# Splitting the start-up loads of x and the constants over two DMA queues, and dividing the final output accumulation, add and store into five parts

A Trainium2 kernel in raw Bass, reviewed for correctness before it was run.

## The reference

~~~python
import math
import jax, jax.numpy as jnp
from jax import lax
import numpy as np
D_MODEL = 1024
BATCH = 1
SEQ = 256
DEPTH = 1
HEAD_DIM = 64
NSA_HEADS = 8
NSA_GROUPS = 2
NSA_HPG = NSA_HEADS // NSA_GROUPS
CMP_LEN = 32
CMP_STRIDE = 16
CMP_HIDDEN = 256
SEL_BLOCK = 64
SEL_TOPN = 16
WINDOW = 512
SB_HEADS = 8
Q_BLOCK = 128
ROPE_THETA = 10000.0
PEER_HEADS = 8
PEER_NKEYS = 128
PEER_N_EXPERTS = PEER_NKEYS * PEER_NKEYS
PEER_QDIM = 256
PEER_TOPK = 16
PEER_CHUNK = 128
EPS = 1e-6
NEG = -1e30
NSA_W = NSA_HEADS * HEAD_DIM
KV_W = NSA_GROUPS * HEAD_DIM
SB_W = SB_HEADS * HEAD_DIM
IN_WIDTH = NSA_W + 6 * KV_W + 3 * NSA_HEADS + 3 * SB_W + 2 * D_MODEL
kernel_name = "hybrid_nsa_stickbreaking_peer_block"
def rms_norm(x, g):
    xf = x.astype(jnp.float32)
    return xf * lax.rsqrt(jnp.mean(xf * xf, axis=-1, keepdims=True) + EPS) * g.astype(jnp.float32)
def rope(x, pos):
    half = HEAD_DIM // 2
    freqs = ROPE_THETA ** (-jnp.arange(half, dtype=jnp.float32) / half)
    ang = pos.astype(jnp.float32)[:, None] * freqs[None, :]
    cos, sin = jnp.cos(ang), jnp.sin(ang)
    x1, x2 = x[..., :half], x[..., half:]
    return jnp.concatenate([x1 * cos - x2 * sin, x2 * cos + x1 * sin], axis=-1)
def compress(tok, pos_emb, w1, w2):
    s = tok.shape[2]
    nc = (s - CMP_LEN) // CMP_STRIDE + 1
    idx = jnp.arange(nc)[:, None] * CMP_STRIDE + jnp.arange(CMP_LEN)[None, :]
    blocks = tok[:, :, idx] + pos_emb.astype(jnp.float32)
    flat = blocks.reshape(blocks.shape[0], blocks.shape[1], nc, CMP_LEN * HEAD_DIM)
    return jax.nn.gelu(flat @ w1) @ w2
def token_mixers(xn, w_in, q_norm_g, k_norm_g, cmp_pos_k, cmp_pos_v, cmp_k_w1, cmp_k_w2,
                 cmp_v_w1, cmp_v_w2, w_branch_nsa, w_branch_sb, w_out):
    b, s, _ = xn.shape
    scale = 1.0 / math.sqrt(HEAD_DIM)
    pos = jnp.arange(s)
    proj = xn @ w_in
    c0 = NSA_W
    c1 = c0 + 6 * KV_W
    c2 = c1 + 3 * NSA_HEADS
    c3 = c2 + 3 * SB_W
    q_n, kv_n, g_n, qkv_sb, br_g = jnp.split(proj, [c0, c1, c2, c3], axis=-1)
    q = q_n.reshape(b, s, NSA_GROUPS, NSA_HPG, HEAD_DIM).transpose(0, 2, 3, 1, 4)
    q = rope(rms_norm(q, q_norm_g), pos)
    kv = kv_n.reshape(b, s, 6, NSA_GROUPS, HEAD_DIM).transpose(2, 0, 3, 1, 4)
    k_c, v_c, k_s, v_s, k_w, v_w = kv[0], kv[1], kv[2], kv[3], kv[4], kv[5]
    nc = (s - CMP_LEN) // CMP_STRIDE + 1
    cmp_end = jnp.arange(nc) * CMP_STRIDE + CMP_LEN - 1
    kc = rope(rms_norm(compress(k_c, cmp_pos_k, cmp_k_w1, cmp_k_w2), k_norm_g[0]), cmp_end)
    vc = compress(v_c, cmp_pos_v, cmp_v_w1, cmp_v_w2)
    k_s = rope(rms_norm(k_s, k_norm_g[1]), pos)
    k_w = rope(rms_norm(k_w, k_norm_g[2]), pos)
    ns = s // SEL_BLOCK
    n_sel = min(SEL_TOPN, ns)
    ks_blocks = k_s.reshape(b, NSA_GROUPS, ns, SEL_BLOCK, HEAD_DIM)
    vs_blocks = v_s.reshape(b, NSA_GROUPS, ns, SEL_BLOCK, HEAD_DIM)
    pad = ((0, 0), (0, 0), (WINDOW, 0), (0, 0))
    kw_pad = jnp.pad(k_w, pad)
    vw_pad = jnp.pad(v_w, pad)
    g_nsa = jax.nn.sigmoid(g_n.reshape(b, s, 3, NSA_GROUPS, NSA_HPG).transpose(2, 0, 3, 4, 1))
    c_start = jnp.arange(nc) * CMP_STRIDE
    j_start = jnp.arange(ns) * SEL_BLOCK
    overlap = jnp.clip(jnp.minimum(c_start[:, None] + CMP_LEN, j_start[None, :] + SEL_BLOCK)
                       - jnp.maximum(c_start[:, None], j_start[None, :]), 0).astype(jnp.float32) / CMP_LEN
    bi = jnp.arange(b)[:, None, None, None]
    gi = jnp.arange(NSA_GROUPS)[None, :, None, None]
    blk = jnp.arange(ns)
    sb = qkv_sb.reshape(b, s, 3, SB_HEADS, HEAD_DIM).transpose(2, 0, 3, 1, 4)
    q_sb, k_sb, v_sb = sb[0], sb[1], sb[2]
    def block_fn(bidx):
        t0 = bidx * Q_BLOCK
        t = t0 + jnp.arange(Q_BLOCK)
        qb = lax.dynamic_slice_in_dim(q, t0, Q_BLOCK, axis=3)
        sc = jnp.einsum('bghtd,bgcd->bghtc', qb, kc) * scale
        cmask = cmp_end[None, :] <= t[:, None]
        has_c = (t >= CMP_LEN - 1).astype(jnp.float32)[:, None]
        pc = jax.nn.softmax(jnp.where(cmask, sc, NEG), axis=-1) * has_c
        o_cmp = jnp.einsum('bghtc,bgcd->bghtd', pc, vc)
        imp = jnp.einsum('bghtc,cj->bgtj', pc, overlap)
        cur = t // SEL_BLOCK
        forced = (blk[None, :] == 0) | (blk[None, :] == cur[:, None]) | (blk[None, :] == cur[:, None] - 1)
        valid = blk[None, :] * SEL_BLOCK <= t[:, None]
        score = jnp.where(forced, 1e4, jnp.where(valid, imp, -1e4))
        _, sel = lax.top_k(score, n_sel)
        ks_g = ks_blocks[bi, gi, sel]
        vs_g = vs_blocks[bi, gi, sel]
        ss = jnp.einsum('bghtd,bgtnld->bghtnl', qb, ks_g) * scale
        spos = sel[..., None] * SEL_BLOCK + jnp.arange(SEL_BLOCK)
        smask = spos <= t[None, None, :, None, None]
        ps = jax.nn.softmax(jnp.where(smask[:, :, None], ss, NEG), axis=(-2, -1))
        o_sel = jnp.einsum('bghtnl,bgtnld->bghtd', ps, vs_g)
        kwb = lax.dynamic_slice_in_dim(kw_pad, t0, WINDOW + Q_BLOCK, axis=2)
        vwb = lax.dynamic_slice_in_dim(vw_pad, t0, WINDOW + Q_BLOCK, axis=2)
        wpos = t0 - WINDOW + jnp.arange(WINDOW + Q_BLOCK)
        wmask = (wpos[None, :] >= 0) & (wpos[None, :] <= t[:, None]) & (wpos[None, :] > t[:, None] - WINDOW)
        sw = jnp.einsum('bghtd,bgkd->bghtk', qb, kwb) * scale
        pw = jax.nn.softmax(jnp.where(wmask, sw, NEG), axis=-1)
        o_win = jnp.einsum('bghtk,bgkd->bghtd', pw, vwb)
        gb = lax.dynamic_slice_in_dim(g_nsa, t0, Q_BLOCK, axis=4)[..., None]
        o_nsa = gb[0] * o_cmp + gb[1] * o_sel + gb[2] * o_win
        qsb = lax.dynamic_slice_in_dim(q_sb, t0, Q_BLOCK, axis=2)
        z = jnp.einsum('bhtd,bhsd->bhts', qsb, k_sb) * scale
        m = pos[None, :] < t[:, None]
        l1m = jnp.where(m, jax.nn.log_sigmoid(-z), 0.0)
        after = lax.cumsum(l1m, axis=3, reverse=True) - l1m
        a_w = jnp.where(m, jnp.exp(jax.nn.log_sigmoid(z) + after), 0.0)
        o_sb = jnp.einsum('bhts,bhsd->bhtd', a_w, v_sb)
        return o_nsa, o_sb
    o_nsa_all, o_sb_all = lax.map(block_fn, jnp.arange(s // Q_BLOCK))
    o_nsa = o_nsa_all.transpose(1, 0, 4, 2, 3, 5).reshape(b, s, NSA_W)
    o_sb = o_sb_all.transpose(1, 0, 3, 2, 4).reshape(b, s, SB_W)
    gate_a, gate_b = jnp.split(jax.nn.sigmoid(br_g), 2, axis=-1)
    merged = gate_a * (o_nsa @ w_branch_nsa) + gate_b * (o_sb @ w_branch_sb)
    return merged @ w_out
def peer(xn, wq, subkeys, u, v):
    d = xn.shape[-1]
    tokens = xn.reshape(-1, PEER_CHUNK, d)
    def chunk_fn(xc):
        q = (xc @ wq).reshape(PEER_CHUNK, PEER_HEADS, 2, PEER_QDIM // 2)
        sc = jnp.einsum('thpd,pkd->thpk', q, subkeys)
        sv, si = lax.top_k(sc, PEER_TOPK)
        cand = sv[:, :, 0, :, None] + sv[:, :, 1, None, :]
        cv, ci = lax.top_k(cand.reshape(PEER_CHUNK, PEER_HEADS, PEER_TOPK * PEER_TOPK), PEER_TOPK)
        i1 = jnp.take_along_axis(si[:, :, 0], ci // PEER_TOPK, axis=-1)
        i2 = jnp.take_along_axis(si[:, :, 1], ci % PEER_TOPK, axis=-1)
        e = i1 * PEER_NKEYS + i2
        g = jax.nn.softmax(cv.astype(jnp.float32), axis=-1)
        act = jax.nn.gelu(jnp.einsum('td,thkd->thk', xc, u[e]))
        return jnp.einsum('thk,thkd->td', g * act, v[e])
    return lax.map(chunk_fn, tokens).reshape(xn.shape)
def setup_inputs(seed: int = 0) -> dict:
    key = jax.random.key(seed)
    ks = jax.random.split(key, 20)
    f = jnp.float32
    nrm = lambda k, shape, sc: jax.random.normal(k, shape, f) * sc
    L = DEPTH
    return {
        "x": nrm(ks[0], (BATCH, SEQ, D_MODEL), 1.0),
        "norm1_g": 1.0 + nrm(ks[1], (L, D_MODEL), 0.02),
        "w_in": nrm(ks[2], (L, D_MODEL, IN_WIDTH), D_MODEL ** -0.5),
        "q_norm_g": 1.0 + nrm(ks[3], (L, HEAD_DIM), 0.02),
        "k_norm_g": 1.0 + nrm(ks[4], (L, 3, HEAD_DIM), 0.02),
        "cmp_pos_k": nrm(ks[5], (L, CMP_LEN, HEAD_DIM), 0.1),
        "cmp_pos_v": nrm(ks[6], (L, CMP_LEN, HEAD_DIM), 0.1),
        "cmp_k_w1": nrm(ks[7], (L, CMP_LEN * HEAD_DIM, CMP_HIDDEN), (CMP_LEN * HEAD_DIM) ** -0.5),
        "cmp_k_w2": nrm(ks[8], (L, CMP_HIDDEN, HEAD_DIM), CMP_HIDDEN ** -0.5),
        "cmp_v_w1": nrm(ks[9], (L, CMP_LEN * HEAD_DIM, CMP_HIDDEN), (CMP_LEN * HEAD_DIM) ** -0.5),
        "cmp_v_w2": nrm(ks[10], (L, CMP_HIDDEN, HEAD_DIM), CMP_HIDDEN ** -0.5),
        "w_branch_nsa": nrm(ks[11], (L, NSA_W, D_MODEL), NSA_W ** -0.5),
        "w_branch_sb": nrm(ks[12], (L, SB_W, D_MODEL), SB_W ** -0.5),
        "w_out": nrm(ks[13], (L, D_MODEL, D_MODEL), D_MODEL ** -0.5),
        "norm2_g": 1.0 + nrm(ks[14], (L, D_MODEL), 0.02),
        "peer_w_query": nrm(ks[15], (L, D_MODEL, PEER_HEADS * PEER_QDIM), D_MODEL ** -0.5),
        "peer_subkeys": nrm(ks[16], (L, 2, PEER_NKEYS, PEER_QDIM // 2), (PEER_QDIM // 2) ** -0.5),
        "peer_u": nrm(ks[17], (L, PEER_N_EXPERTS, D_MODEL), D_MODEL ** -0.5),
        "peer_v": nrm(ks[18], (L, PEER_N_EXPERTS, D_MODEL), 0.5),
    }
def reference(x, norm1_g, w_in, q_norm_g, k_norm_g, cmp_pos_k, cmp_pos_v, cmp_k_w1, cmp_k_w2,
              cmp_v_w1, cmp_v_w2, w_branch_nsa, w_branch_sb, w_out, norm2_g, peer_w_query,
              peer_subkeys, peer_u, peer_v):
    h = x.astype(jnp.float32)
    for l in range(DEPTH):
        xn = rms_norm(h, norm1_g[l])
        h = h + token_mixers(xn, w_in[l], q_norm_g[l], k_norm_g[l], cmp_pos_k[l], cmp_pos_v[l],
                             cmp_k_w1[l], cmp_k_w2[l], cmp_v_w1[l], cmp_v_w2[l],
                             w_branch_nsa[l], w_branch_sb[l], w_out[l])
        hn = rms_norm(h, norm2_g[l])
        h = h + peer(hn, peer_w_query[l], peer_subkeys[l], peer_u[l], peer_v[l])
    return h.astype(x.dtype)
_drawn_inputs = setup_inputs
def setup_inputs(seed=0):
    import zlib
    import numpy as np
    out = dict(_drawn_inputs(seed))
    spreads = {}
    factors = {'q_norm_g': 4.612, 'k_norm_g': 5.526, 'cmp_pos_k': 2.995}
    for name, (base, spread) in spreads.items():
        noise = np.random.default_rng([zlib.crc32(name.encode()), seed]).standard_normal(out[name].shape)
        drawn = base * np.exp(spread * noise) if base else spread * noise
        out[name] = __import__('jax').numpy.asarray(drawn.astype(out[name].dtype))
    for name, factor in factors.items():
        out[name] = (out[name] * factor).astype(out[name].dtype)
    return out
~~~

## The kernel before

This version passed the check below.

Parts that the change does not touch are left out, as marked.

~~~python
from contextlib import ExitStack
import numpy as np
import concourse.bass as bass
from concourse import mybir
F32 = mybir.dt.float32
F32R = mybir.dt.float32r
U32 = mybir.dt.uint32
ALU = mybir.AluOpType
ACT = mybir.ActivationFunctionType
AXX = mybir.AxisListType.X
P = 128
D = 1024
T = 256
TB = T // P
KT = D // P
HD = 64
NH = 8
NG = 2
NC_ = (T - 32) // 16 + 1
CL = 32
CH = 256
TOPK = 16
NK = 128
NBLK = 128
EPS = 1e-6
NEG = -1e30
SCALE = 0.125
T_KC, T_VC = 0, 1
T_KV, T_Q = (2, 3, 4, 5), (10, 11, 12, 13)
T_W1 = (6, 7, 8, 9, 14, 15, 16, 17)
T_QSB, T_KSB = 18, 22
T_VSB = 26
T_GATE = 30
T_BR = 46
T_WQ = 62
N_PRE = 78
N_ALL = N_PRE + 2 * NBLK
RING = 4
SPLIT = 3
UNROLL = 12
WARM = 3
ROUTER = 62
GT = UNROLL // 2
MID = P // 2
FEW = P // NH
# ... lines 46 to 48 left out
NGRP = EDGE0 // 4
NGRP_V = FEW0 // 4
APART = 7
G_FEW, G_MID, G_EDGE, G_LATE = 0, FEW, FEW + MID, 2 * FEW + MID
G_ALL = G_LATE + P
HALF = NBLK // 2
GRING = 4
EARLY = 7
EXP_AT = (4, 18, 50)
PARAMS = dict(g2=8, qg=64, kgc=64, kgs=128, posk=16, posv=16, w2k=128, w2v=128, subk=256, gw=192)
CONSTS = dict(cos=128, sin=128, cosc=64, sinc=64, tri=128, ones=128, mask=384 + 2 * NC_, msb=384, hasc=1, fold=32)
KEPT = dict(ident=128, iota=128, iota16=16, g1=8, tok=1, cell=8)
def offsets(table):
    out, at = {}, 0
    for k, n in table.items():
        out[k] = (at, n)
        at += n
    return out, at
PAR, NPAR = offsets(PARAMS)
CST, NCST = offsets(CONSTS)
KEP, NKEP = offsets(KEPT)
def build(nc, x_d, wpre_d, u_d, v_d, par_d, cst_d, kep_d, out_d):
    with ExitStack() as ctx:
        def sb(name, shape, dt=F32):
            return ctx.enter_context(nc.sbuf_tensor(name, shape, dt))
        def sem(name):
            return ctx.enter_context(nc.semaphore(name))
        bank = [ctx.enter_context(nc.psum_tensor(f"bank{i}", [P, 512], F32)) for i in range(8)]
        u_bank = (bank[5], bank[3], bank[4])
        q_bank = [(bank[a], bank[b]) for a, b in ((1, 2), (4, 5), (1, 2), (4, 5), (1, 2), (0, 3), (4, 5), (1, 2))]
        big = sb("big", [P, NBLK * T])
        raw = sb("raw", [P, RING, 1024])
        hi = sb("hi", [P, SPLIT, 1024], F32R)
        lo = sb("lo", [P, SPLIT, 1024], F32R)
        x2 = sb("x2", [P, 8, 2, T], F32R)
        xhi, xlo = x2[:, :, 0, :], x2[:, :, 1, :]
        xlo_out = sb("xlo_out", [P, 2, T])
        auxh = sb("auxh", [P, SPLIT * T], F32R)
        auxl = sb("auxl", [P, SPLIT * T], F32R)
        kep = sb("kep", [P, NKEP])
        eT = sb("eT", [P, 3, P])
        gw2 = sb("gw2", [P, T, 2], F32R)
        same = sb("same", [P, 2, 4, HALF])
        oneA = sb("oneA", [P, 2, 4, 2, HALF], F32R)
        gsum = sb("gsum", [P, HALF, 4])
        oneB = sb("oneB", [P, 2, 4, P], F32R)
        chosen_w = sb("chosen_w", [P, 2 * P])
        chosen_at = sb("chosen_at", [P, P], U32)
        mid_at = sb("mid_at", [P, P], U32)
        gring = sb("gring", [P, GRING, G_ALL])
        edge_parts = sb("edge_parts", [P, GRING, P])
        few_parts, mid_parts = (x2[:, :, :, :].rearrange("p k w t -> p (k w t)")[:, y * GRING * P:(y + 1) * GRING * P].bitcast(
            F32).rearrange("p (z c) -> p z c", z=GRING) for y in range(2))
        gate_d = nc.dram_tensor("gate_d", (NBLK * P * P, 1), F32, kind="Internal").ap()
        mid_d = nc.dram_tensor("mid_d", (NBLK * P * P, 1), F32, kind="Internal").ap()
        mid_tiles = mid_d.rearrange("(e p t) o -> e p (t o)", e=NBLK, p=P)
        mid_rows = mid_d.rearrange("(z p c) o -> z p (c o)", z=16, p=P)
        few_d = nc.dram_tensor("few_d", (NBLK * P * P, 1), F32, kind="Internal").ap()
        few_tiles = few_d.rearrange("(e p t) o -> e p (t o)", e=NBLK, p=P)
        few_rows = few_d.rearrange("(z p c) o -> z p (c o)", z=16, p=P)
        edge_d = nc.dram_tensor("edge_d", (NBLK * P * P, 1), F32, kind="Internal").ap()
        edge_tiles = edge_d.rearrange("(e p t) o -> e p (t o)", e=NBLK, p=P)
        edge_rows = edge_d.rearrange("(z p c) o -> z p (c o)", z=16, p=P)
        gate_tiles = gate_d.rearrange("(e p t) o -> e p (t o)", e=NBLK, p=P)
        gate_rows = gate_d.rearrange("(z p c) o -> z p (c o)", z=16, p=P)
        flatA, flatB = (oneA[:, :, :, :, :].rearrange("p q t r k -> p (q t r k)"),
                        oneB[:, :, :, :].rearrange("p q t k -> p (q t k)"))
        flatG = gw2[:, :, :].rearrange("p t r -> p (t r)")
        tables = flatG[:, T:2 * T]
        edge_w, mid_w, few_w = (tables[:, a:a + n].bitcast(F32) for a, n in ((0, FEW), (32, MID), (160, FEW)))
        edge_at, mid_to, few_at = (tables[:, a:a + n].bitcast(U32) for a, n in ((16, FEW), (96, MID), (176, FEW)))
        ohi = [flat[:, z * T:(z + 1) * T] for flat, n in ((flatB, 4), (auxh, 3), (flatG, 1)) for z in range(n)]
        olo = [flat[:, z * T:(z + 1) * T] for flat, n in ((flatA, 4), (auxl, 3)) for z in range(n)] + [flatG[:, T:2 * T]]
        out_parts = ((0, 4, flatB, flatA), (4, 3, auxh[:, :], auxl[:, :]), (7, 1, flatG[:, 0:T], flatG[:, T:2 * T]))
        mixh, mixl = xhi[:, 0:2, :], xlo[:, 0:2, :]
        xq = [flat[:, 2 * z * T:2 * (z + 1) * T] for flat, n in ((flatB, 2), (flatA, 2), (auxh, 1), (auxl, 1), (flatG, 1))
              for z in range(n)]
        xqh = [two[:, 0:T] for two in xq] + [auxh[:, 2 * T:3 * T]]
        xql = [two[:, T:2 * T] for two in xq] + [auxl[:, 2 * T:3 * T]]
        gwh, gwl = (gw2[:, :, :].rearrange("p t r -> p (t r)")[:, z * 192:(z + 1) * 192] for z in range(2))
        out_parts_v = ((0, 0, 512), (0, 512, 512), (1, 0, 512), (1, 512, 512))
        at = [0]
        def carve(n, start=None):
            if start is not None:
                at[0] = start
            a = at[0]
            at[0] += n
            assert at[0] <= NBLK * T
            return big[:, a:a + n]
        h = carve(TB * D).rearrange("p (b d) -> p b d", b=TB)
        par = carve(NPAR)
        cst = carve(NCST)
        def pv(k):
            a, n = PAR[k]
            return par[:, a:a + n]
        def cv_(k):
            a, n = CST[k]
            return cst[:, a:a + n]
        ident = kep[:, KEP["ident"][0]:KEP["ident"][0] + P]
        iota = kep[:, KEP["iota"][0]:KEP["iota"][0] + P]
        iota16 = kep[:, KEP["iota16"][0]:KEP["iota16"][0] + 16]
        g1 = kep[:, KEP["g1"][0]:KEP["g1"][0] + 8]
        tok_at = kep[:, KEP["tok"][0]:KEP["tok"][0] + 1]
        cell_at = kep[:, KEP["cell"][0]:KEP["cell"][0] + NH]
        xs = carve(TB * D).rearrange("p (b d) -> p b d", b=TB)
        st = carve(64)
        eps = carve(1)
        gcq, gsq = (carve(128).rearrange("p (b d) -> p b d", b=2) for _ in range(2))
        gck, gsk = (carve(256).rearrange("p (b s d) -> p b s d", b=2, s=2) for _ in range(2))
        gcc, gsc = carve(64), carve(64)
        nrm_at = at[0]
        nrm_n, nrm_a, nrm_b, nrm_q, nrm_c = carve(512), carve(512), carve(512), carve(512), carve(128)
        qrot = carve(1024).rearrange("p (b c) -> p b c", b=2)
        krdup = carve(1024).rearrange("p (b s c) -> p b s c", b=2, s=4)
        kcd = carve(256)
        vsw = carve(512).rearrange("p (b c) -> p b c", b=2)
        vcs = carve(128)
        qT = carve(1024).rearrange("p (a t) -> p a t", a=4)
        kT = carve(1024).rearrange("p (a t) -> p a t", a=4)
        kcT = carve(32).rearrange("p (g c) -> p g c", g=2)
        qsbT = carve(1024).rearrange("p (a t) -> p a t", a=4)
        ksbT = carve(1024).rearrange("p (a t) -> p a t", a=4)
        vsb = carve(1024).rearrange("p (b c) -> p b c", b=2)
        ghid = carve(120)
        zeros = carve(2 * CH)
        hidn = zeros[0:30, :]
        gsig = carve(48)
        gexpT = carve(T)[0:24, :]
        ggate = carve(48).rearrange("p (h c) -> p h c", c=6)
        sm = [z.rearrange("p (i c) -> p i c", i=2)
              for z in (carve(2 * 828), xs.rearrange("p b d -> p (b d)")[:, 0:2 * 828])]
        att = carve(4 * 32).rearrange("p (q i c) -> p q i c", q=2, i=2)
        pT = (carve(1024), qrot.rearrange("p b c -> p (b c)"))
        stick_x, stick_l = (carve(768).rearrange("p (i c) -> p i c", i=2) for _ in range(2))
        stick_p, stick_m = (big[:, nrm_at + 768 * z:nrm_at + 768 * (z + 1)].rearrange("p (i c) -> p i c", i=2)
                            for z in range(2))
        stick_a = krdup.rearrange("p b s c -> p (b s c)")[:, 0:768].rearrange("p (i c) -> p i c", i=2)
        z_bank = (bank[2], bank[1])
        gates_at = at[0]
        gates = carve(4096).rearrange("p (a t) -> p a t", a=16)
        stok = big[:, gates_at:gates_at + 962]
        hparts = gates[:, 4:6, :]
        oT = carve(2048).rearrange("p (a t) -> p a t", a=8)
        mrg = carve(2 * 768).rearrange("p (q c) -> p q c", q=2)
        rB = qrot[:, 0, 0:T]
        xn = krdup.rearrange("p b s c -> p (b s c)")[:, 0:2 * T].rearrange("p (q t) -> p q t", q=2)
        qst = cst[:, 0:1024].rearrange("p (q c) -> p q c", q=2)
        w1 = carve(8 * 1024, start=24576).rearrange("p (n c) -> p n c", n=8)
        sc = carve(4096, start=23040)
        tkv, tki = carve(512), carve(512)
        cval = carve(256)
        caf, cbf = carve(256), carve(256)
        i1f, i2f = carve(256), carve(256)
        gwt = carve(256)
        stg2 = [carve(256) for _ in range(2)]
        stg = [carve(256) for _ in range(4)]
        eqt = [[carve(256) for _ in range(2)] for _ in range(2)]
        key_at = tki.bitcast(U32)
        pair_row, pair_col = caf.bitcast(U32), cbf.bitcast(U32)
        smx = carve(32)
        rs2 = carve(2)
        assert at[0] <= (NBLK - 1) * T
        nought = carve(T, start=(NBLK - 1) * T)
        loaded = [sem(f"tile_loaded{i}") for i in range(RING)]
        par_in = sem("par_in")
        cst_in = sem("cst_in")
        x0_in = [sem(f"x0_in{f}") for f in range(2)]
        x1_in = [sem(f"x1_in{f}") for f in range(2)]
        w1_in = [sem(f"w1_in{z}") for z in range(8)]
        kep_in = sem("kep_in")
        gate_in = [sem(f"gate_in{z}") for z in range(GRING)]
        scattered = sem("scattered")
        mid_scattered = sem("mid_scattered")
        few_scattered = sem("few_scattered")
        edge_scattered = sem("edge_scattered")
        hi_done = sem("hi_done")
        lo_done = sem("lo_done")
        tile_used = sem("tile_used")
        dve_step = sem("dve_step")
        act_step = sem("act_step")
        N = {}
        def S(name):
            if name not in N:
                N[name] = sem(name)
            return N[name]
        def is_split(n):
            return n not in T_W1
        def splits(n):
            return n - sum(w < n for w in T_W1)
        def slot(n):
            return splits(n) % SPLIT
        def slot_user(n):
            m = n - 1
            while not is_split(m) or splits(m) > splits(n) - SPLIT:
                m -= 1
            return m
        def branch_tile(i):
            return T_BR + max(2 * i - 1, 0)
        def out_tile(i):
            return T_BR + min(2 * i + 2, 15)
        def mix_splits(i):
            first = branch_tile(i) + SPLIT
            return range(first, first + (1 if i == 0 else 3 if i == 7 else 2))
        def each_tile(eng, count, body):
            steps = count // UNROLL
            if steps > 1:
                with eng.Fori(0, steps) as i:
                    for j in range(UNROLL):
                        body(i, j)
                for j in range(count - steps * UNROLL):
                    body(steps, j)
            else:
                for j in range(count):
                    body(0, j)
        block = ctx.enter_context(nc.Block())
        @block.sync
        def _(sp):
            for f in range(2):
                c = slice(f * 512, (f + 1) * 512)
                sp.dma_start(h[:, 0, c], x_d[0:P, c]).then_inc(x0_in[f], 16)
            for f in range(2):
                c = slice(f * 512, (f + 1) * 512)
                sp.dma_start(h[:, 1, c], x_d[P:2 * P, c]).then_inc(x1_in[f], 16)
            def load(slot, src):
                sp.dma_start(raw[:, slot, :], src).then_inc(loaded[slot], 16)
            load(0, wpre_d[0])
            load(1, wpre_d[1])
            sp.dma_start(par, par_d).then_inc(par_in, 16)
            load(2, wpre_d[2])
            sp.dma_start(cst, cst_d).then_inc(cst_in, 16)
            load(3, wpre_d[3])
            w1_between = {5: (0, 1), 10: (2,), 11: (3,), 12: (4, 5), 13: (6, 7)}
            for n in range(RING, T_QSB + RING):
                if is_split(n):
                    sp.wait_ge(lo_done, splits(n) - RING + 1)
                    load(splits(n) % RING, wpre_d[n])
                for z in w1_between.get(n, ()):
                    sp.dma_start(w1[:, z, :], wpre_d[T_W1[z]]).then_inc(w1_in[z], 16)
            def stream(src, first, at_, count):
                def one(i, j):
                    sp.wait_ge(lo_done, i * UNROLL + splits(first + at_ + j - RING + 1))
                    load(splits(first + at_ + j) % RING,
                         src[bass.ds(i * UNROLL + (at_ + j), 1)].rearrange("a p c -> (a p) c"))
                each_tile(sp, count, one)
            begin = T_QSB + RING
            stream(wpre_d, 0, begin, T_WQ + 8 - begin)
            sp.wait_ge(S("h_sum"), 2 * TB)
            for b in range(TB):
                sp.dma_start(out_d[b * P:(b + 1) * P, :], h[:, b, :]).then_inc(S("h_saved"), 16)
            stream(wpre_d, 0, T_WQ + 8, N_PRE - T_WQ - 8)
            stream(u_d, N_PRE, 0, NBLK - 4)
            sp.wait_ge(scattered, 16 * 16 * NH)
            sp.wait_ge(edge_scattered, 16 * FEW)
            for m in range(GRING):
                sp.dma_start(gring[:, m, G_LATE:G_ALL], gate_tiles[m]).then_inc(gate_in[m], 16)
                sp.dma_start(edge_parts[:, m, :], edge_tiles[m]).then_inc(gate_in[m], 16)
            stream(u_d, N_PRE, NBLK - 4, 4)
            for m in range(GRING):
                sp.wait_ge(lo_done, splits(N_PRE + NBLK + m - RING + 1))
                load(splits(N_PRE + NBLK + m) % RING, v_d[m])
            def v_and_gates(i, j, upper=False):
                sp.wait_ge(lo_done, i * UNROLL + splits(N_PRE + NBLK + GRING + j - RING + 1))
                load(splits(N_PRE + NBLK + GRING + j) % RING,
                     v_d[bass.ds(i * UNROLL + (GRING + j), 1)].rearrange("a p c -> (a p) c"))
                sp.wait_ge(S("gated"), i * UNROLL + (j + 1))
                block_at = bass.ds(i * UNROLL + (GRING + j), 1)
                z = j % GRING
                sp.dma_start(gring[:, z, G_LATE:G_ALL],
                             gate_tiles[block_at].rearrange("a p t -> (a p) t")).then_inc(gate_in[z], 16)
                sp.dma_start(edge_parts[:, z, :],
                             edge_tiles[block_at].rearrange("a p t -> (a p) t")).then_inc(gate_in[z], 16)
                if upper:
                    sp.dma_start(mid_parts[:, z, :],
                                 mid_tiles[block_at].rearrange("a p t -> (a p) t")).then_inc(gate_in[z], 16)
                    sp.dma_start(few_parts[:, z, :],
                                 few_tiles[block_at].rearrange("a p t -> (a p) t")).then_inc(gate_in[z], 16)
            each_tile(sp, HALF - GRING, v_and_gates)
            sp.wait_ge(S("h_saved"), 16 * TB)
            sp.wait_ge(tile_used, N_PRE + NBLK + T // 32)
            for b in range(TB):
                sp.dma_start(h[:, b, :], out_d[b * P:(b + 1) * P, :]).then_inc(S("h_back"), 16)
            sp.wait_ge(few_scattered, 16 * FEW)
            sp.wait_ge(mid_scattered, 16 * MID)
            each_tile(sp, HALF, lambda i, j: v_and_gates(i, HALF - GRING + j, upper=True))
            for z, (b, c, w) in enumerate(out_parts_v):
                sp.wait_ge(S("out_ready"), z + 1)
                sp.dma_start(out_d[b * P:(b + 1) * P, c:c + w], h[:, b, c:c + w]).then_inc(S("stored"), 16)
            sp.wait_ge(S("stored"), 16 * len(out_parts_v))
        @block.tensor
        def _(pe):
            def need(n):
                pe.wait_ge(hi_done, splits(n + 1))
                pe.wait_ge(lo_done, splits(n + 1))
# ... lines 342 to 445 left out
            for _ in range(WARM):
                pe.matmul(bank[0][:, :], zeros[:, 0:P], zeros, start=True, stop=True)
            pe.wait_ge(kep_in, 16)
            transpose_x()
            kc_out, vc_out = bank[0][:, 0:T], bank[3][:, 0:T]
# ... lines 451 to 539 left out
            m.then_inc(S("kcT_ready"), 1)
            rows = (slice(0, HD), slice(HD, P))
            def scores(p, br):
                g = p // 2
# ... lines 544 to 548 left out
                else:
                    pe.wait_ge(S("masked"), 2 * p + br)
                for c0, q_, w_ in ((0, slice(0, P), P), (P, slice(P, T), T)):
                    for i, r in enumerate(rows):
                        m = pe.matmul(bank[4 + i][:, c0:c0 + w_], qT[r, p, q_], kT[r, 2 * br + g, 0:w_],
# ... lines 554 to 594 left out
            def log_sums(p):
                pe.wait_ge(S("l_masked"), p + 1)
                for i in range(2):
                    L = stick_l[:, i, :]
# ... lines 599 to 602 left out
            def by_values(p):
# ... lines 604 to 606 left out
                for br in range(2):
                    vcol = slice((2 * br + g) * HD, (2 * br + g + 1) * HD)
                    p0 = 384 * br
                    for i, r in enumerate(rows):
# ... lines 611 to 618 left out
                for i, r in enumerate(rows):
                    vcol = slice((2 * p + i) * HD, (2 * p + i + 1) * HD)
                    pe.matmul(bank[3][r, T:2 * T], vsb[:, 0, vcol], stick_a[:, i, 0:T], start=True, stop=False)
                for i, r in enumerate(rows):
                    vcol = slice((2 * p + i) * HD, (2 * p + i + 1) * HD)
                    m = pe.matmul(bank[3][r, T + P:2 * T], vsb[:, 1, vcol], stick_a[:, i, T:384], start=False, stop=True)
                m.then_inc(S("osb"), 1)
# ... lines 626 to 778 left out
            for j in range(HALF - 13, HALF):
                g_and_u(0, j)
            pe.wait_ge(S("folded"), HALF - 2)
            g_group(0, NGRP, GT)
            def v_tile(i, j, base, first=False, parts=None):
                n = V0 + base + j
                s, z = slot(n), n % SPLIT
                loop_need(i, n)
                if parts is None:
                    pe.wait_ge(S("wlo_done"), i * UNROLL + (base + j + 1))
                for b in range(TB):
                    if parts is not None:
                        pe.wait_ge(S("wlo_done" if b else "wlo_tokens"), base + j + 1 if b else parts)
                    c0 = z * T + b * P
                    wh, wl = auxh[:, c0:c0 + P], auxl[:, c0:c0 + P]
                    three = ((wh, hi), (wh, lo), (wl, hi))
                    for st_, (a_, w_) in enumerate(three):
                        for f in range(2):
                            m = pe.matmul(bank[2 * b + f][:, :], a_, w_[:, s, f * 512:(f + 1) * 512],
                                          start=(first and st_ == 0), stop=False, skip_group_check=True)
                m.then_inc(tile_used, 1)
            def last_two():
                for b, c, w in out_parts_v:
                    for j in (NBLK - 2, NBLK - 1):
                        n = V0 + j
                        s, z = slot(n), n % SPLIT
                        if (b, c) == (0, 0):
                            loop_need(0, n)
                            pe.wait_ge(S("wlo_done"), j + 1)
                        c0 = z * T + b * P
                        wh, wl = auxh[:, c0:c0 + P], auxl[:, c0:c0 + P]
                        for st_, (a_, w_) in enumerate(((wh, hi), (wh, lo), (wl, hi))):
                            m = pe.matmul(bank[2 * b + c // 512][:, c % 512:c % 512 + w], a_, w_[:, s, c:c + w],
                                          start=False, stop=(j == NBLK - 1 and st_ == 2), skip_group_check=True)
                    m.then_inc(S("sum_ready"), 1)
            def g_and_v(j):
                if j % APART == 0 and j < APART * (NGRP_V - 1):
                    g_group(0, NGRP + 1 + j // APART, GT)
                v_tile(0, j, 1)
            v_tile(0, 0, 0, first=True, parts=1)
            for j in range(HALF - 4):
                g_and_v(j)
            each_tile(pe, NBLK - 3 - (HALF - 4), lambda i, j: v_tile(i, j, 1 + HALF - 4))
            last_two()
        @block.scalar
        def _(act):
            own = [0]
            def link(ins):
                own[0] += 1
                ins.then_inc(act_step, 1)
                act.wait_ge(act_step, own[0])
            def split_hi(n):
                act.wait_ge(loaded[splits(n) % RING], 16 * (splits(n) // RING + 1))
                if n >= SPLIT:
                    act.wait_ge(tile_used, slot_user(n) + 1)
                act.activation(hi[:, slot(n), :], raw[:, splits(n) % RING, :], ACT.Copy).then_inc(hi_done, 1)
            def squares(b):
                act.activation(xs[:, b, :], h[:, b, :], ACT.Square, accum_out=st[:, b:b + 1]).then_inc(S("sq"), 1)
            def rstd(u, v):
                act.wait_ge(S("var"), u)
                link(act.activation(v, v, ACT.Ln))
                act.activation(v, v, ACT.Exp, scale=-0.5).then_inc(S("rs"), 1)
            def x_hi(k, which):
                act.wait_ge(S("xT_ready"), (which * KT + k) // 2 + 1)
                act.activation(xhi[:, k, :] if which == 0 else xqh[k], bank[4 + k // 2][:, (k % 2) * T:(k % 2 + 1) * T],
                               ACT.Copy, scale=(g1 if which == 0 else pv("g2"))[:, k:k + 1]).then_inc(S("xhi_ready"), 1)
            def xn_hi(k):
                act.wait_ge(S("xn"), k + 1)
                act.activation(xhi[:, k, :], xn[:, k % 2, :], ACT.Copy).then_inc(S("xn_hi"), 1)
            LN_EXP, GELU = "natural_log_exp_and_others", "gelu_apprx_tanh_and_others"
            act.dma_start(kep[:, :], kep_d).then_inc(kep_in, 16)
            act.preload_act_table_set(LN_EXP)
            for f in range(2):
                c = slice(f * 512, (f + 1) * 512)
                act.wait_ge(x0_in[f], 16)
                act.activation(xs[:, 0, c], h[:, 0, c], ACT.Square,
                               accum_out=st[:, 6 + f:7 + f]).then_inc(S("sq_half"), 1)
            for b in range(TB):
                if b == 0:
                    act.wait_ge(S("sq_half"), 2)
                    act.wait_ge(S("part"), 1)
                    link(act.activation(st[:, 8:9], st[:, 7:8], ACT.Ln, scale=1.0 / D, bias=st[:, 12:13]))
                else:
                    for f in range(2):
                        c = slice(f * 512, (f + 1) * 512)
                        act.wait_ge(x1_in[f], 16)
                        act.activation(xs[:, 1, c], h[:, 1, c], ACT.Square,
                                       accum_out=st[:, 16 + f:17 + f]).then_inc(S("sq_half"), 1)
                    act.wait_ge(S("sq_half"), 4)
                    act.wait_ge(S("part"), 2)
                    link(act.activation(st[:, 9:10], st[:, 17:18], ACT.Ln, scale=1.0 / D, bias=st[:, 13:14]))
                act.activation(st[:, 8 + b:9 + b], st[:, 8 + b:9 + b], ACT.Exp, scale=-0.5).then_inc(S("rs0"), 1)
            split_hi(0)
            act.wait_ge(kep_in, 16)
            for k in range(KT):
                x_hi(k, 0)
            split_hi(1)
            act.wait_ge(par_in, 16)
            act.activation(gwh, pv("gw"), ACT.Copy).then_inc(S("gw_hi"), 1)
            for n in (2, 3, 4, 5, 10, 11):
                split_hi(n)
            act.wait_ge(tile_used, T_KV[3] + 1)
            for b in range(TB):
                m = act.activation(nrm_a[:, b * T:(b + 1) * T], bank[6 + b][:, 0:T], ACT.Square)
            m.then_inc(S("sqk"), 1)
            for b in range(TB):
                m = act.activation(vsw[:, b, :], bank[6 + b][:, T:512], ACT.Copy)
            m.then_inc(S("vsw"), 1)
            def hidden_parts(w):
                act.wait_ge(tile_used, T_W1[4 * w + 3] + 1)
                act.activation(hparts[:, w, :], bank[1 + w][:, 0:CH], ACT.Copy).then_inc(S("hid_parts"), 1)
            act.wait_ge(S("gn_ready"), 1)
            act.activation(gexpT, bank[2][0:24, 0:T], ACT.Exp, scale=-1.0).then_inc(S("gn_exp"), 1)
            rstd(1, st[:, 16:24])
            split_hi(12)
            hidden_parts(0)
            split_hi(13)
            split_hi(18)
            split_hi(19)
            act.wait_ge(tile_used, T_Q[3] + 1)
            act.wait_ge(S("krot"), 1)
            for b in range(TB):
                m = act.activation(nrm_a[:, 0:512] if b == 0 else nrm_q, bank[4 + b][:, :], ACT.Square)
            m.then_inc(S("sqk"), 1)
            split_hi(20)
            hidden_parts(1)
            rstd(2, st[:, 32:48])
            act.preload_act_table_set(GELU)
            split_hi(21)
            for w in range(2):
                act.wait_ge(S("hid_sum"), w + 1)
                act.activation(hidn[:, w * CH:(w + 1) * CH], bank[1 + w][0:30, CH:2 * CH],
                               ACT.Gelu_apprx_tanh).then_inc(S("hid"), 1)
            act.preload_act_table_set(LN_EXP)
            def qksb_out(i):
                act.wait_ge(tile_used, T_QSB + 2 * i + 2)
                dst = (qsbT if i < 2 else ksbT)[:, 2 * (i % 2):2 * (i % 2) + 2, :]
                act.activation(dst, bank[(0, 3)[i % 2]][:, :].rearrange("p (a t) -> p a t", a=2), ACT.Copy,
                               scale=SCALE if i < 2 else 1.0).then_inc(S("qksb_out"), 1)
            split_hi(22)
            qksb_out(0)
# ... lines 920 to 1160 left out
            def head_slices(z):
                return slice(z * FEW, (z + 1) * FEW), slice(z * 16, z * 16 + 16)
            def move_edge(z):
                part, picks = head_slices(z)
                move(part, slice(EDGE0, P), picks, edge_at, edge_w, "edge_moved")
            def move_mid(z):
                part = slice(z * MID, (z + 1) * MID)
                move(part, slice(MID0, EDGE0), part, mid_to, mid_w, "mid_moved")
            def move_few(z):
                part, picks = head_slices(z)
                move(part, slice(FEW0, MID0), picks, few_at, few_w, "few_moved")
            for j in range(10):
                u_step_g(0, j)
# ... lines 1174 to 1215 left out
        def _(dve):
# ... lines 1217 to 1233 left out
            def norm_block(b):
# ... lines 1235 to 1245 left out
                if b == 0:
                    dve.wait_ge(kep_in, 16)
                dve.tensor_scalar(xs[:, b, 0:P], ident, y, t, ALU.mult, ALU.mult).then_inc(S("xs_ready"), 1)
            def norm_x():
# ... lines 1250 to 1274 left out
            def windows(w):
                dve.wait_ge(tile_used, w + 1)
                pos = pv("posk" if w == 0 else "posv")
                for g in range(NG):
                    for l2 in range(2):
                        src = bank[3 * w][g * HD:(g + 1) * HD, l2:T]
                        win = bass.AP(src.tensor, src.offset, [list(src.ap[0]), [2, 16], [16, NC_]])
                        r = slice(l2 * HD, (l2 + 1) * HD)
                        m = dve.tensor_tensor(tok[r, w, :, g, :], win,
                                              pos[r, :].unsqueeze(2).broadcast_to([HD, 16, NC_]), ALU.add)
# ... lines 1285 to 1343 left out
            for b in range(TB):
# ... lines 1345 to 1347 left out
                for s in range(2):
                    gc = gck[:, b, s, :].unsqueeze(1).broadcast_to([P, 2, HD])
                    gs = gsk[:, b, s, :].unsqueeze(1).broadcast_to([P, 2, HD])
                    two = slice(2 * s, 2 * s + 2)
                    dve.tensor_tensor(a_[:, two, :], n[:, two, :], gc, ALU.mult)
                    dve.tensor_tensor(b_[:, two, 0:32], n[:, two, 32:64], gs[:, :, 0:32], ALU.mult)
# ... lines 1354 to 1502 left out
            for f in range(2):
                for b in range(TB):
                    if 2 * f + b < 3:
                        dve.wait_ge(S("mixed"), 2 * f + b + 1)
                    else:
                        dve.wait_ge(tile_used, T_WQ)
                    c = slice(f * 512, (f + 1) * 512)
                    dve.tensor_tensor(h[:, b, c], h[:, b, c], bank[2 * b + f][:, :], ALU.add).then_inc(S("h_sum"), 1)
            for k in range(KT):
# ... lines 1512 to 1553 left out
            def early_lo(t):
                n = N_PRE + t + SPLIT
                for f in range(2):
                    c = slice(f * 512, (f + 1) * 512)
                    dve.wait_ge(S("half_hi"), 2 * t + f + 1)
                    dve.tensor_tensor(lo[:, slot(n), c], raw[:, splits(n) % RING, c],
# ... lines 1560 to 1566 left out
            def choose_keys(c):
                k2 = [slice((2 * c + p_) * 16, (2 * c + p_ + 1) * 16) for p_ in range(2)]
                chains(top16([(sc[:, (2 * c + p_) * P:(2 * c + p_ + 1) * P], tkv[:, k2[p_]], key_at[:, k2[p_]])
                              for p_ in range(2)], P))
            query_splits()
            def choose_pairs(c, tile):
                cc = (c, c + 1)
                c16 = [slice(z * 16, z * 16 + 16) for z in cc]
                ops = [lambda c_=c_: dve.tensor_tensor(
                    stg[c_ % 4].rearrange("p (a b) -> p a b", a=16),
# ... lines 1577 to 1607 left out
            def numbers(c0, c1, tile0, tile1):
                of_heads = slice(c0 * 16, c1 * 16)
                of_keys = slice(c0 * 32, c1 * 32)
                dve.wait_ge(dve_step, own[0])
                link(dve.tensor_scalar(pair_row[:, of_heads], pair_col[:, of_heads], 4, None, ALU.logical_shift_right))
# ... lines 1613 to 1627 left out
            def addresses(c0, c1):
                of_heads = slice(c0 * 16, c1 * 16)
                link(dve.scalar_tensor_tensor(caf[:, of_heads], i1f[:, of_heads], 128.0, i2f[:, of_heads], ALU.mult, ALU.add))
                dve.tensor_scalar(chosen_at[:, c0 * 16 - P:c1 * 16 - P], caf[:, of_heads], float(P), tok_at,
# ... lines 1632 to 1813 left out
            dve.wait_ge(S("h_back"), 16 * TB)
            for z, (b, c, w) in enumerate(out_parts_v):
                dve.wait_ge(S("sum_ready"), z + 1)
                dve.tensor_tensor(h[:, b, c:c + w], h[:, b, c:c + w], bank[2 * b + c // 512][:, c % 512:c % 512 + w],
# ... lines 1818 to 1953 left out
def constants():
    f = np.float32
    cst, kep = np.zeros((P, NCST), f), np.zeros((P, NKEP), f)
    def put(name, x):
        at, n = CST[name]
# ... lines 1959 to 1981 left out
    put("fold", np.where(r % 32 == np.arange(32)[None], 1.0, 0.0))
    kep[:, KEP["ident"][0]:KEP["ident"][0] + P] = np.eye(P)
    kep[:, KEP["iota"][0]:KEP["iota"][0] + P] = k
    kep[:, KEP["iota16"][0]:KEP["iota16"][0] + 16] = np.arange(16)[None]
    kep[:, KEP["tok"][0]] = r[:, 0]
    t, z = np.arange(P)[:, None], np.arange(NH)[None]
    kep[:, KEP["cell"][0]:KEP["cell"][0] + NH] = np.where(
        t >= EDGE0, z * FEW + t - EDGE0, np.where(t >= MID0, z // 4 * MID + t - MID0, z * FEW + t - FEW0))
    return cst, kep
def kernel(**inputs):
    import concourse.bacc as bacc
    from concourse.bass_utils import run_bass_kernel_spmd
    a = {k: np.asarray(v) for k, v in inputs.items()}
    wpre, u, v, par = lay_out(a)
    cst, kep = constants()
    kep[:, KEP["g1"][0]:KEP["g1"][0] + 8] = a["norm1_g"][0].reshape(KT, P).T
    arrays = dict(x_d=np.ascontiguousarray(a["x"][0]), wpre_d=wpre, u_d=u, v_d=v, par_d=par, cst_d=cst, kep_d=kep)
    nc = bacc.Bacc("TRN2", target_bir_lowering=False, num_devices=1, dynamic_dma_scratch_size=8192)
    args = [nc.dram_tensor(k, x.shape, mybir.dt.from_np(x.dtype), kind="ExternalInput").ap() for k, x in arrays.items()]
    args.append(nc.dram_tensor("out_d", (T, D), F32, kind="ExternalOutput").ap())
# ... lines 2002 to 2005 left out
~~~

## The change

The change shortens both ends of the kernel. At the start, the column halves of x are issued from two queues: SP brings the first halves of both token blocks and then `kep`, while ACT brings the second halves, so that issue time overlaps. At the end, the last 512-column output part becomes two parts of 256. DVE can then add the first half and SP can store it while TensorE is still finishing the second, leaving a smaller add and store exposed after the last matmul.

~~~diff
--- before.py
+++ after.py
@@ -125,9 +125,9 @@
               for z in range(n)]
         xqh = [two[:, 0:T] for two in xq] + [auxh[:, 2 * T:3 * T]]
         xql = [two[:, T:2 * T] for two in xq] + [auxl[:, 2 * T:3 * T]]
         gwh, gwl = (gw2[:, :, :].rearrange("p t r -> p (t r)")[:, z * 192:(z + 1) * 192] for z in range(2))
-        out_parts_v = ((0, 0, 512), (0, 512, 512), (1, 0, 512), (1, 512, 512))
+        out_parts_v = ((0, 0, 512), (0, 512, 512), (1, 0, 512), (1, 512, 256), (1, 768, 256))
         at = [0]
         def carve(n, start=None):
             if start is not None:
                 at[0] = start
@@ -262,14 +262,11 @@
                     body(0, j)
         block = ctx.enter_context(nc.Block())
         @block.sync
         def _(sp):
-            for f in range(2):
-                c = slice(f * 512, (f + 1) * 512)
-                sp.dma_start(h[:, 0, c], x_d[0:P, c]).then_inc(x0_in[f], 16)
-            for f in range(2):
-                c = slice(f * 512, (f + 1) * 512)
-                sp.dma_start(h[:, 1, c], x_d[P:2 * P, c]).then_inc(x1_in[f], 16)
+            sp.dma_start(h[:, 0, 0:512], x_d[0:P, 0:512]).then_inc(x0_in[0], 16)
+            sp.dma_start(h[:, 1, 0:512], x_d[P:2 * P, 0:512]).then_inc(x1_in[0], 16)
+            sp.dma_start(kep[:, :], kep_d).then_inc(kep_in, 16)
             def load(slot, src):
                 sp.dma_start(raw[:, slot, :], src).then_inc(loaded[slot], 16)
             load(0, wpre_d[0])
             load(1, wpre_d[1])
@@ -845,9 +842,10 @@
             def xn_hi(k):
                 act.wait_ge(S("xn"), k + 1)
                 act.activation(xhi[:, k, :], xn[:, k % 2, :], ACT.Copy).then_inc(S("xn_hi"), 1)
             LN_EXP, GELU = "natural_log_exp_and_others", "gelu_apprx_tanh_and_others"
-            act.dma_start(kep[:, :], kep_d).then_inc(kep_in, 16)
+            act.dma_start(h[:, 0, 512:D], x_d[0:P, 512:D]).then_inc(x0_in[1], 16)
+            act.dma_start(h[:, 1, 512:D], x_d[P:2 * P, 512:D]).then_inc(x1_in[1], 16)
             act.preload_act_table_set(LN_EXP)
             for f in range(2):
                 c = slice(f * 512, (f + 1) * 512)
                 act.wait_ge(x0_in[f], 16)
~~~

## The check

The check is the build for the chip, then a run in the instruction-level simulator with its race detector on. The run must end, and the outputs must be finite and agree with the reference within bounds. The ways it can end:

A. it passes
B. a data race: two accesses to the same memory (SBUF, PSUM or DRAM) that nothing orders, a PSUM bank conflict among them
C. a semaphore race: a wait that different increments can meet, or an increment or clear that is not ordered with a wait and can change what the wait sees
D. deadlock or hang: instructions wait on each other for ever, whether the build finds the cycle, the simulator stops, or the run times out
E. NaN or inf turns up in an output or on the way
F. wrong values: finite, but they differ from the reference by more than the check allows
G. a read of memory that was never written or still holds another tile's data, or an access out of bounds
H. the build refuses the kernel: no space, an operand or instruction that the hardware rules do not allow, or a check of the builder such as low-precision accumulation
I. the chip stops the program with an error

## The review, before the run

**Start-up loads.** The four x pieces keep their destinations and semaphores: `h[:, 0, 0:512]` raises `x0_in[0]`, `h[:, 1, 0:512]` raises `x1_in[0]`, and ACT's two loads raise `x0_in[1]` and `x1_in[1]`. Together they cover both blocks and all 1024 columns once. Each semaphore gets one increment of 16, and the ACT waits shown ask for 16. No visible code relies on the order of loads within a queue. Safe.

**`kep`.** It moves from ACT to SP with the same single increment of `kep_in`. PE, ACT and DVE all show `wait_ge(kep_in, 16)`. The DMA issues precede any wait on their queues, so no cycle arises. Safe.

**Counts at the tail.** PE, DVE and SP all iterate over `out_parts_v`, now five entries. `sum_ready` reaches 5 and DVE waits for 1 to 5. SP waits for `out_ready` 1 to 5, and the last wait is `16 * len(out_parts_v)` = 80, matching five stores. Neither `last_two` nor its parts increment `tile_used`. No deadlock or semaphore race appears here.

**Indices.** For `(1, 512, 256)` the bank is 2 + 1 = 3, columns 0:256. For `(1, 768, 256)` it is 2 + 768 // 512 = 3, columns 256:512. The slices of `h`, `out_d` and the weights use `c:c + w` and stay within 1024.

**Accumulation.** Both new parts use `start=False`, so neither clears the bank's written-bits. Each gets all six products of tiles 126 and 127 (three products per tile). The sums equal the old ones, and every element has been written by earlier V tiles.

**Output memory.** The saved `h` is read back under `h_back` before the final add. Each final store waits for its own `out_ready`, and the five regions are disjoint.

**PSUM bank 3.** This deserves the least trust. The old list had four parts and four banks: part z was complete in its bank before DVE touched it, while PE moved on to another bank. Parts four and five now share bank 3.

The sequence is as follows:
- PE issues six matmuls into `bank[3][:, 0:256]`, the last carrying `m.then_inc(S("sum_ready"), 1)`, which takes the count to 4.
- PE goes straight on to six matmuls into `bank[3][:, 256:512]`. `loop_need` and `wlo_done` are awaited only under `(b, c) == (0, 0)`, so nothing stops PE here.
- DVE passes `dve.wait_ge(S("sum_ready"), z + 1)` with z = 3 and reads `bank[3][:, 0:256]` as the PSUM operand of its add.

Nothing orders that read with the second group of writes. PE does not wait for `out_ready`, and DVE does not wait for `sum_ready` = 5. All 128 partitions are involved, so every quadrant is shared.

Disjoint columns do not help. The Trainium skill's page "PSUM — Partial Sum Buffer" makes the unit of conflict the bank and the 32-partition quadrant. A TensorE write concurrent with a VectorE read there is a collision, even at different columns.

The times overlap too. At 2.4 GHz and one column per cycle, six 256-column matmuls take at least 640 ns. The DVE read takes about (120 + 256) / 0.96 = 392 ns. DVE's preceding 512-column add takes about 658 ns, roughly as long as PE's fourth part, so DVE is free near the moment the fifth part begins.

Other visible code keeps to bank granularity. `kc_out` and `vc_out` sit in banks 0 and 3, and `x_hi` waits per pair of k in one bank. The old tail did the same.

The race detector may compare only bytes, in which case the columns are disjoint and the values are right. That is the main route to a pass.

A: 0.19
B: 0.74
C: 0.01
D: 0.01
E: 0.005
F: 0.01
G: 0.01
H: 0.015
I: 0.01

Forecast: B.

## The result

The version failed with a data race.

~~~text
PsumBankConflict: PSUM bank conflict (core 0): DVE READ(bank3) and the earlier PE WRITE(bank3) both use PSUM bank 3, partitions 0-31, and nothing orders them: the earlier instruction is PE instruction #5957 and engine DVE is only synchronized with PE instructions through #5951. Two engines may not access one 2048-byte PSUM bank within the same 32-partition quadrant at the same time, reads included and whether or not their bytes overlap (here partitions 0-127 on PE and 0-127 on DVE): the bank is one single-ported RAM per partition and the hardware does not arbitrate. On trn2 the NEFF runs to completion and NRT reports TRAINIUM_NC_ERROR_TYPE_PSUM_COLLISION (NRT_EXEC_COMPLETED_WITH_ERR, code 1004), a colliding read can return corrupted data and a colliding Activation or DVE write is mostly dropped; measured for every pairing of a PE write, an Activation read or write and a DVE read or write in one block, clean across quadrants and across banks. Order the two with a semaphore wait, or put them on different banks. (neuron-cc's scheduler fences such pairs, in a pass concourse does not run; Tile serializes the accesses to each PSUM bank.)
Prior Instruction I-5394 :  PE Matmult out=[dt.float32@bank3_set+256:[[512, 128], [1, 256]]] in=[dt.float32r@hi_set+1792:[[3072, 128], [1, 256]], dt.float32r@auxl_set+128:[[768, 128], [1, 128]]] start_tensor_calc=False stop_tensor_calc=True tile_size=(128, 128) tile_position=(0, 0)  update:S[sum_ready]++1
Current Instruction I-10804 : DVE TensorTensor wait:S[sum_ready]>=4 out=[dt.float32@big_set+1536:[[32768, 128], [1, 256]]] in=[dt.float32@big_set+1536:[[32768, 128], [1, 256]], dt.float32@bank3_set:[[512, 128], [1, 256]]] op=AluOpType.add  update:S[out_ready]++1
~~~

## The repair

A later version passed the same check. Against the failing version:

~~~diff
--- before.py
+++ after.py
@@ -120,19 +120,19 @@
         ohi = [flat[:, z * T:(z + 1) * T] for flat, n in ((flatB, 4), (auxh, 3), (flatG, 1)) for z in range(n)]
         olo = [flat[:, z * T:(z + 1) * T] for flat, n in ((flatA, 4), (auxl, 3)) for z in range(n)] + [flatG[:, T:2 * T]]
         out_parts = ((0, 4, flatB, flatA), (4, 3, auxh[:, :], auxl[:, :]), (7, 1, flatG[:, 0:T], flatG[:, T:2 * T]))
         mixh, mixl = xhi[:, 0:2, :], xlo[:, 0:2, :]
         xq = [flat[:, 2 * z * T:2 * (z + 1) * T] for flat, n in ((flatB, 2), (flatA, 2), (auxh, 1), (auxl, 1), (flatG, 1))
               for z in range(n)]
         xqh = [two[:, 0:T] for two in xq] + [auxh[:, 2 * T:3 * T]]
         xql = [two[:, T:2 * T] for two in xq] + [auxl[:, 2 * T:3 * T]]
         gwh, gwl = (gw2[:, :, :].rearrange("p t r -> p (t r)")[:, z * 192:(z + 1) * 192] for z in range(2))
-        out_parts_v = ((0, 0, 512), (0, 512, 512), (1, 0, 512), (1, 512, 256), (1, 768, 256))
+        out_parts_v = ((0, 0, 512), (0, 512, 512), (1, 0, 512), (1, 512, 512))
         at = [0]
         def carve(n, start=None):
             if start is not None:
                 at[0] = start
             a = at[0]
             at[0] += n
             assert at[0] <= NBLK * T
             return big[:, a:a + n]
         h = carve(TB * D).rearrange("p (b d) -> p b d", b=TB)
~~~

## Why

The fault lies in the new list `out_parts_v = (..., (1, 512, 256), (1, 768, 256))` taken together with `last_two` and the DVE add loop, which both walk it. The bank is `bank[2 * b + c // 512]`, so c = 512 and c = 768 with b = 1 both give bank 3. The columns are `c % 512`, giving 0:256 and 256:512. With the old four entries each part had a bank of its own.

The order of events follows from the code.

- For each part PE issues two tiles times three products, six matmuls, and the last carries `m.then_inc(S("sum_ready"), 1)`. After part four the count is 4.
- PE then starts part five. `loop_need` and the `wlo_done` wait stand under `if (b, c) == (0, 0):`, so PE waits for nothing before it writes `bank[3][:, 256:512]`.
- DVE, at z = 3, waits for `sum_ready` at 4 and reads `bank[3][:, 0:256]`. That wait covers part four only.

The tool message shows the same arithmetic. The DVE instruction is `wait:S[sum_ready]>=4` and reads `bank3_set` with 256 columns. DVE is synchronized with PE "through #5951", and the PE write is #5957, six later, which is one part. That write goes to `bank3_set+256`, has `stop_tensor_calc=True` and `update:S[sum_ready]++1`. Its operands are `auxl_set+128` (z = 0, b = 1) and `hi_set+1792` (slot 1, column 768). It is therefore the last matmul of part five, the `(wl, hi)` product of tile NBLK - 1. All 128 partitions are used on both sides, so every quadrant is shared. The tool states that byte overlap does not matter.

The repair changes one line back: the last entry is `(1, 512, 512)` again. Bank 3 then belongs to part four alone. PE issues no further part after it, and `sum_ready` at 4 is raised by the last matmul that writes the bank, so the DVE read follows every PE write to bank 3. This is a cure, because the unordered pair no longer exists. Its price is the finer split of the last part, which is given up.

The lines at the start of the kernel, the x halves on SP and ACT and `kep` on SP, are not touched by the repair. They stay in the later version that passed, so they had no part in the failure.

To keep five parts, DVE could wait for `sum_ready` at 5 before its fourth add, or PE could wait for the fourth `out_ready` before part five. Either would order the pair but stop the fourth add from overlapping part five's matmuls; neither was run. The tool message also names different banks as a way out.

The message names an unordered pair. It does not show whether the two accesses overlapped in simulated time. Nor does any run show whether the five-part version would otherwise have given right values.

## On a chip

Yes, it can do harm if the two accesses overlap in time: the skill page "PSUM — Partial Sum Buffer" reports that a TensorE write and a VectorE read of one bank and quadrant raise `PSUM_COLLISION` with status 1004, even at disjoint columns, and that colliding reads mostly get wrong data. The code has no wait that prevents the overlap; whether it would occur on every run is not shown.

## The review in hindsight

The review was right in letter and place. The deciding step was to map the two new parts to a bank, "Parts four and five now share bank 3", and then to look for a wait in either direction: "PE does not wait for `out_ready`, and DVE does not wait for `sum_ready` = 5." It also took the bank and quadrant, not the bytes, as the unit of conflict.

It left open that "The race detector may compare only bytes"; the tool message closes this, since it objects "whether or not their bytes overlap". The nanosecond estimate supports the claim that the accesses can meet, but the message itself rests on missing order and names no times. Its clearing of the start-up DMA changes is borne out by the later version, which keeps them and passes.

## What to carry to other kernels

When an output is cut into finer parts so that one engine can drain while TensorE still accumulates, compute the PSUM bank of every part. Two parts in one bank and quadrant need an order, in one direction or the other, between the drain of the first and the writes of the second, even when their columns are disjoint. A wait for the earlier part's own completion does not cover later matmuls into the same bank. Where overlap is the aim, look for a cut at bank boundaries, and check that each drain still waits for the last write to its own bank.
